# A change to a kernel

A Trainium2 kernel in raw Bass. Each change is traced through the code before it is run; then its result is given, and at the end why.

## The inputs

From the reference program:

~~~python
D_MODEL = 1024
BATCH = 1
SEQ = 1024
DEPTH = 2
DEC_BATCH = 8
DEC_SEQ = 1
PAST_LEN = 4096
PAGE_SIZE = 128
N_A_LAYERS = DEPTH // 2
N_B_LAYERS = DEPTH - N_A_LAYERS
HG_HEAD_K = 128
HG_HEADS = D_MODEL // HG_HEAD_K
HG_HEAD_V = D_MODEL // HG_HEADS
HG_KEY_DIM = HG_HEADS * HG_HEAD_K
HG_VAL_DIM = HG_HEADS * HG_HEAD_V
HG_CHUNK = 64
ATT_HEAD_DIM = 64
ATT_Q_HEADS = D_MODEL // ATT_HEAD_DIM
ATT_KV_HEADS = max(1, ATT_Q_HEADS // 8)
ATT_GROUP = ATT_Q_HEADS // ATT_KV_HEADS
ATT_Q_DIM = ATT_Q_HEADS * ATT_HEAD_DIM
WINDOW = 128
ATT_BLOCK = WINDOW
ROPE_THETA = 500000.0
ROT_DIM = ATT_HEAD_DIM // 4
NORM_EPS = 1e-6
MASK_VALUE = -1e30
kernel_name = 'yoco_hgrn2_swa_sink_decode_step'
F32 = jnp.float32
_drawn_inputs = setup_inputs
def setup_inputs(seed: int = 0) -> dict:
    key = jax.random.key(seed)
    ks = jax.random.split(key, 20)
    D = D_MODEL
    w_rows = min(WINDOW, PAST_LEN)
    a_in = 2 * HG_KEY_DIM + 2 * HG_VAL_DIM
    b_in = 2 * ATT_Q_DIM
    kv_out = 2 * ATT_KV_HEADS * ATT_HEAD_DIM
    nrm = jax.random.normal
    return {
        'x_prompt': nrm(ks[0], (BATCH, SEQ, D), F32),
        'x_sample': nrm(ks[1], (DEC_BATCH, DEC_SEQ, D), F32),
        'state_hgrn': 0.5 * nrm(ks[2], (N_A_LAYERS, DEC_BATCH, HG_HEADS, HG_HEAD_K, HG_HEAD_V), F32),
        'cache_k_win': nrm(ks[3], (DEC_BATCH, w_rows, ATT_KV_HEADS, ATT_HEAD_DIM), F32),
        'cache_v_win': nrm(ks[4], (DEC_BATCH, w_rows, ATT_KV_HEADS, ATT_HEAD_DIM), F32),
        'a_norm': 1.0 + 0.05 * nrm(ks[5], (N_A_LAYERS, D), F32),
        'a_w_in': nrm(ks[6], (N_A_LAYERS, D, a_in), F32) * D ** -0.5,
        'a_lb_logits': nrm(ks[7], (N_A_LAYERS, HG_KEY_DIM), F32),
        'a_gnorm': 1.0 + 0.05 * nrm(ks[8], (N_A_LAYERS, HG_HEAD_V), F32),
        'a_w_out': nrm(ks[9], (N_A_LAYERS, HG_VAL_DIM, D), F32) * HG_VAL_DIM ** -0.5,
        'kv_norm': 1.0 + 0.05 * nrm(ks[10], (D,), F32),
        'w_kv': nrm(ks[11], (D, kv_out), F32) * D ** -0.5,
        'b_norm': 1.0 + 0.05 * nrm(ks[12], (N_B_LAYERS, D), F32),
        'b_w_in': nrm(ks[13], (N_B_LAYERS, D, b_in), F32) * D ** -0.5,
        'b_sinks': nrm(ks[14], (N_B_LAYERS, ATT_Q_HEADS), F32),
        'b_w_out': nrm(ks[15], (N_B_LAYERS, ATT_Q_DIM, D), F32) * ATT_Q_DIM ** -0.5,
        'final_norm': 1.0 + 0.05 * nrm(ks[16], (D,), F32),
    }
def setup_inputs(seed=0):
    import zlib
    import numpy as np
    out = dict(_drawn_inputs(seed))
    spreads = {}
    factors = {'b_norm': 8.0, 'b_sinks': 8.0}
    for name, (base, spread) in spreads.items():
        noise = np.random.default_rng([zlib.crc32(name.encode()), seed]).standard_normal(out[name].shape)
        drawn = base * np.exp(spread * noise) if base else spread * noise
        out[name] = __import__('jax').numpy.asarray(drawn.astype(out[name].dtype))
    for name, factor in factors.items():
        out[name] = (out[name] * factor).astype(out[name].dtype)
    return out
~~~

## The kernel

This version passes the check below. Parts that the changes do not touch are left out, as marked.

~~~python
from contextlib import ExitStack
import concourse.bass as bass
from concourse import mybir
D = 1024
P = 128
KT = D // P
SEQ, DEC = 1024, 8
T = SEQ + DEC
NU = 3
TU = T // NU
TQ = T // 4
HEADS = 8
NC = SEQ // P
LEVELS = (1, 2, 4, 8, 16, 32, 64)
NL = len(LEVELS)
PIECES = ((1, 0), (2, 1), (2, 0), (3, 2), (3, 0), (3, 1))
# ... lines 17 to 30 left out
HK = KT // 2
NQ = 4 * NC
# ... lines 33 to 58 left out
        for m in range(HEADS - 1):
            slots[m + 1].append(("N", m, "act"))
    if it == HEADS + 1:
        slots[2].append(("N", HEADS - 1, "act"))
    return [g for s in slots for g in s]
GROUPS = [g for it in range(HEADS + 2) for g in turn_groups(it)]
GINDEX = {(name, r): i for i, (name, r, _) in enumerate(GROUPS)}
READ_COUNT = {}
for _who in ("act", "dve"):
    _n = 0
    for _g in GROUPS:
        if _g[2] == _who:
            _n += {"D": 2, "P": 3}.get(_g[0][0], 1)
            READ_COUNT[_g[0], _g[1]] = _n
NBANK_R = 5
def unit_bank(u):
    if u < 2 * NU:
        return u
    if u // NU == N_KV + 1:
        return (4, 5, 3)[u % NU]
    return u % (2 if NU * N_B2 <= u < NU * (N_BO + KT) else 3)
BEFORE = [max([v for v in range(u) if unit_bank(v) == unit_bank(u)], default=-1) for u in range(NU * NBLK)]
def gates_fill(s):
    return (36, 60, 90)[s + 3] if s < 0 else min(360, 90 + 270 * (s + 1) // 16)
def output_fill(s):
    return 18 * max(0, s - 15)
GATE_END = [min(s for s in range(-3, NQ) if gates_fill(s) >= 24 * (g + 1)) for g in range(NU * (HP - BG_FIRST))]
OUT_END = [min(s for s in range(NQ) if output_fill(s) >= 12 * (g + 1)) for g in range(NU * KT)]
SLOT = (2, 3, 4, 5, 0, 1, 6, 7)
def out_unit(f, i, m):
    return NU * N_BO + NU * KT * f + KT * i + m
def end_step(n):
    g = NU * (n - N_B2) + 2
    return -4 if g < 0 else GATE_END[g]
def half_step(h):
    if h < 6:
        return end_step(N_B2 + 2 + h // 2) + 1
    return h + 12 if h < KT else OUT_END[2 * KT + h - KT] + 1
def build(nc, ctx, ins, outs):
    fp32, fp32r, bf16, u8 = mybir.dt.float32, mybir.dt.float32r, mybir.dt.bfloat16, mybir.dt.uint8
    ALU, ACT = mybir.AluOpType, mybir.ActivationFunctionType
    AX = mybir.AxisListType
    x_d, w_d, gain_d, lbl_d, st_d, lmask_d, imask_d, ident_d, cs_d, amask_d, smask_d, sink_d, sinks_d, kc_d, vc_d, xt_d, xs_d = ins
    y_d, stp_d, sts_d, kwin_d, vwin_d = outs
    h1_d = nc.dram_tensor("h1_spill", [P, KT, T], fp32, kind="Internal").ap()
    vs_d = nc.dram_tensor("sample_values", [HEADS, P, DEC], fp32, kind="Internal").ap()
    rn_d = nc.dram_tensor("head_scales", [HEADS, 4, TQ], fp32, kind="Internal").ap()
    os_d = nc.dram_tensor("sample_outputs", [HEADS, DEC, P], fp32, kind="Internal").ap()
    sg_d = nc.dram_tensor("gate_spill", [P, HP, T], fp32, kind="Internal").ap()
    base = (nc.sbuf_base + 31) // 32 * 32
    at = [base]
    size = {fp32: 4, fp32r: 4, bf16: 2, u8: 1}
    def sb(name, shape, dt, cursor=at):
        n = size[dt]
        for s in shape[1:]:
            n *= s
# ... lines 115 to 119 left out
    XH, XL = sb("XH", [P, KT, T], fp32r), sb("XL", [P, KT, T], fp32r)
    AR = sb("AR", [P, KT, T], fp32r, [at[0]])
    A = sb("A", [P, KT, T], fp32)
# ... lines 123 to 168 left out
    VP = sb("VP", [P, NC, P], fp32, [rb_[0]])
    rb_[0] += 2 * 4 * NC * 192
    WXH, WXL = sb("WXH", [P, 2, HK, P], fp32r, [rb_[0]]), sb("WXL", [P, 2, HK, P], fp32r, [rb_[0] + 4 * T])
# ... lines 172 to 202 left out
    G = [ctx.enter_context(nc.psum_tensor(f"G{i}", [P, 512], fp32)) for i in range(3)]
    R = [ctx.enter_context(nc.psum_tensor(f"R{i}", [P, 512], fp32)) for i in range(NBANK_R)]
    U = [*G, *R[2:5]]
    RP = (R[3], R[4], R[0])
    def sem(name):
        return ctx.enter_context(nc.semaphore(name))
# ... lines 209 to 293 left out
    cache_in = sem("cache_in")
    d_qs = sem("d_qs")
    d_scores = sem("d_scores")
    d_copied = sem("d_copied")
    d_turned = sem("d_turned")
    d_max = sem("d_max")
    d_exp = sem("d_exp")
    d_prob = sem("d_prob")
    d_ptur = sem("d_ptur")
    d_pcop = sem("d_pcop")
    d_out = sem("d_out")
    d_done = sem("d_done")
    d_gated = sem("d_gated")
    sgd_in = sem("sgd_in")
    dve_small = sem("dve_small")
    gate_soft = sem("gate_soft")
    gate_log = sem("gate_log")
    gate_sig = sem("gate_sig")
    gate_silu = sem("gate_silu")
    sg_out = [sem(f"sg_out{i}") for i in range(NU)]
    sg_in = [sem(f"sg_in{i}") for i in range(2)]
    sc_done = sem("sc_done")
    sc_read = sem("sc_read")
    m_ready = sem("m_ready")
    p_exp = sem("p_exp")
    rd_done = sem("rd_done")
    p_done = sem("p_done")
    pt_done = sem("pt_done")
    pt_early = sem("pt_early")
    pt_late = sem("pt_late")
    pv_done = sem("pv_done")
    gated = sem("gated")
    raw_half = [sem(f"raw_half{i}") for i in range(6)]
    sq2_done = sem("sq2_done")
    sq2_added = sem("sq2_added")
    rb2_done = sem("rb2_done")
    tile_hi = sem("tile_hi")
    tile_lo = sem("tile_lo")
    slice_hi = sem("slice_hi")
    slice_lo = sem("slice_lo")
    dec_hi = sem("dec_hi")
    dec_lo = sem("dec_lo")
    y_done = sem("y_done")
    y_pool = sem("y_pool")
    y_gain = sem("y_gain")
    y_out = sem("y_out")
    h1_out = (h1_out0, h1_out1)
    x_in = [ctx.enter_context(nc.semaphore(f"x_in{k}")) for k in range(KT)]
    raw_in = (raw_in0, raw_in1, raw_in2)
    def lower(ap, h):
        return ap.rearrange("p (n two h) -> p n two h", two=2, h=h)[:, :, 0, :]
    def upper(ap, h):
        return ap.rearrange("p (n two h) -> p n two h", two=2, h=h)[:, :, 1, :]
    def seg(i):
        return slice(i * TU, (i + 1) * TU)
    def half(i):
        return slice(i * 512, (i + 1) * 512)
# ... lines 351 to 357 left out
    def bank(r, name):
        return R[GINDEX[name, r] % NBANK_R]
# ... lines 360 to 364 left out
        at = SEQ - (SEQ >> (l - 1))
        return FP[:, at + odd:at + (SEQ >> l):2]
    def diagonals(r):
        return A[:, r, 0:32 * NC].rearrange("p (c w) -> p c w", c=NC)
    def split_tile(r, l):
        if l == 1 or r == HEADS - 1:
            return QM[:]
        at = 32 * NC
        return A[:, r:r + 2, :].rearrange("p m t -> p (m t)")[:, at:at + 32 * PW].rearrange("p (b w) -> p b w", w=PW)
# ... lines 374 to 382 left out
        at = SEQ - (SEQ >> (l - 1))
# ... lines 384 to 386 left out
    def query(q):
        return divmod(q, NC)
# ... lines 389 to 392 left out
    def half_tile(t, extra, h):
        at = SLOT[h % KT]
        return t[:, at // 2, HK * (at % 2):HK * (at % 2) + HK] if at < 6 else extra[:, at - 6]
    def raw_tile(h):
        at = SLOT[h % 6]
        return WR[:, at // 2, HK * (at % 2):HK * (at % 2) + HK]
    def res_tile(u):
        return RES[u % 6 // 3][:, seg(u % 3)]
    def pair(t, q):
        p, nb = query(q)
        return t[:, 2 * p:2 * p + 2, nb * P:(nb + 1) * P]
    def turned(kb):
        return PT[:].rearrange("p u (b j v w) -> p b j v u w", b=2, j=2, v=2)[:, kb]
    def two_banks(q):
        return q >= Q_TWO and q % NC != 0
    block = ctx.enter_context(nc.Block())
    @block.sync
    def _(sp):
# ... lines 411 to 414 left out
        def load_half(h):
            sp.wait_ge(*lo_value(N_B2 + 2 + h // 2 if h < 6 else N_BO + h - 6))
            ks = slice(0, HK) if h < KT else slice(HK, KT)
            sp.dma_start(raw_tile(h), w_d[N_BO + h % KT][:, ks]).then_inc(raw_half[h % 6], 16)
        sp.dma_start(WR[:, 0, 0:2], w_d[0][:, 0:2]).then_inc(first_in[0], 16)
        for k in range(KT):
            sp.dma_start(A[:, k, :], x_d[:, k, :]).then_inc(x_in[k], 16)
# ... lines 422 to 455 left out
        def sample_outputs(p):
# ... lines 457 to 460 left out
            sp.dma_start(A[:, p, SEQ:T], os_d[p].rearrange("n e -> e n"), allow_slow_non_contiguous=True).then_inc(os_in, 16)
# ... lines 462 to 530 left out
        def store_gate(g):
            j, i = divmod(g, NU)
            sp.wait_ge(gate_silu, g + 1)
            sp.dma_start(sg_d[:, j, seg(i)], EV2[:, seg(i)]).then_inc(sg_out[i], 16)
# ... lines 535 to 549 left out
        def second_residual(u):
            i, m = divmod(u, KT)
            if u == 0:
                sp.wait_ge(d_done, 1)
                sp.wait_ge(h1_out0, 16 * HK)
                sp.wait_ge(h1_out1, 16 * HK)
            if u >= 6:
                sp.wait_ge(unit_read, out_unit(0, 0, 0) + u - 5)
            sp.dma_start(res_tile(u), h1_d[:, m, seg(i)]).then_inc(x_in[u % 6], 16)
        def store_output(i, m):
            sp.wait_ge(y_done, KT * i + m + 1)
            sp.dma_start(y_d[:, m, seg(i)], H1[:, m, seg(i)]).then_inc(y_out, 16)
        for s in range(-3, NQ + 1):
            if 0 <= s + 1 < NQ:
# ... lines 564 to 567 left out
            for h in range(6, 2 * KT):
                if half_step(h - 6) + 1 == s and s < NQ:
# ... lines 570 to 573 left out
            if s == 12:
                sp.dma_start(SGD[:, 0:HK], sg_d[:, 0:HK, SEQ:T]).then_inc(sgd_in, 16)
# ... lines 576 to 578 left out
            if s == 20:
                stored_gates(HP - 1)
                sp.dma_start(SGD[:, HK:HP], sg_d[:, HK:HP, SEQ:T]).then_inc(sgd_in, 16)
# ... lines 582 to 584 left out
        for h in range(6, 2 * KT):
            if half_step(h - 6) + 1 >= NQ:
# ... lines 587 to 593 left out
    def _(pool):
# ... lines 595 to 599 left out
        def rest_part(n):
            pool.wait_ge(hi_done, n + 1)
            nc.gpsimd.tensor_tensor(WL[:, n % 3], WR[:, n % 3], WH[:, n % 3].bitcast(fp32), ALU.subtract
# ... lines 603 to 620 left out
        def update_k(r, l):
# ... lines 622 to 625 left out
            elif l in (1, 3, 6) and copied(r):
                pool.wait_ge(k_copied, 3 * r + (1, 3, 6).index(l) + 1)
# ... lines 628 to 683 left out
        def gate_product(g):
            i = g % NU
            pool.wait_ge(gate_sig, g + 1)
            nc.gpsimd.tensor_tensor(EV2[:, seg(i)], EV2[:, seg(i)], EV[:, seg(i)], ALU.mult).then_inc(gate_silu, 1)
        def normalise(q):
            keys = slice(P if q % NC == 0 else 0, 2 * P)
# ... lines 690 to 705 left out
        def cut_slice(q):
            pool.wait_ge(slice_hi, q - 15)
            nc.gpsimd.tensor_tensor(pair(AR, q), pair(A, q), pair(XL, q).bitcast(fp32), ALU.subtract
                                    ).then_inc(slice_lo, 1)
        for s in range(-3, NQ + 1):
            if 0 <= s + 1 < NQ:
# ... lines 712 to 720 left out
        for i in range(NU):
            for m in range(KT if i < NU - 1 else KT - 1):
                u = KT * i + m
                pool.wait_ge(sq2_done, u + 1)
                if m == 0:
                    ins = nc.gpsimd.tensor_copy(SQA[:, seg(i)], SQ[:, u % 2])
                else:
                    pool.wait_ge(sq2_added, u)
                    ins = nc.gpsimd.tensor_tensor(SQA[:, seg(i)], SQA[:, seg(i)], SQ[:, u % 2], ALU.add)
                ins.then_inc(sq2_added, 1)
        pool.wait_ge(rb2_done, NU + 1)
        for m in range(6, KT):
            pool.wait_ge(y_gain, m - 5)
            nc.gpsimd.tensor_tensor(H1[:, m, seg(2)], H1[:, m, seg(2)], RB[:, seg(2)], ALU.mult).then_inc(y_pool, 1)
    @block.scalar
    def _(act):
# ... lines 737 to 810 left out
        def spread_diagonal(r):
            act.wait_ge(read_dve, READ_COUNT["P3", r])
            for v in range(4):
                rows = slice(32 * v, 32 * v + 32)
                ins = nc.scalar.activation(AT[rows, :, rows], diagonals(r)[rows], ACT.Copy)
            ins.then_inc(at_spread, 1)
        def copy_head(p):
            for name, cols in (("O0", half(0)), ("O1", half(1))):
                act.wait_ge(group_done, group_value(p, name))
                nc.scalar.activation(A[:, p, cols], bank(p, name)[:], ACT.Copy).then_inc(read_act, 1)
# ... lines 821 to 824 left out
        def square_head(m):
# ... lines 826 to 831 left out
            nc.scalar.activation(SQN[:], A[:, m, :], ACT.Square).then_inc(sqn_done, 1)
# ... lines 833 to 849 left out
        for k in range(KT):
            act.wait_ge(x_in[k], 16)
            nc.scalar.activation(XH[:, k, :], A[:, k, :], ACT.Copy, scale=gain[:, GAIN_A, k:k + 1]).then_inc(x_hi_act, 1)
# ... lines 853 to 875 left out
        for i in range(2):
            act.wait_ge(spread, i + 1)
            nc.scalar.activation(RB[:, half(i)], R[i][:], ACT.Copy).then_inc(rb_done, 1)
        act.wait_ge(spread, 3)
        nc.scalar.activation(RB[:, SEQ:T], R[0][:, 0:DEC], ACT.Copy).then_inc(rb_done, 1)
# ... lines 881 to 911 left out
        def cut_output(k):
            act.wait_ge(g_done, k + 1)
            nc.scalar.activation(GR[:, GAT[k], :], A[:, k, :], ACT.Copy).then_inc(cut_hi, 1)
# ... lines 915 to 940 left out
        def rms(turn):
            act.wait_ge(sums_done, turn)
            for i in range(NU):
                ins = nc.scalar.activation(RB[:, seg(i)], R[i][:, 0:TU], ACT.Ln, scale=1.0 / D, bias=eps[:])
            ins.then_inc(ln_done, 1)
            act.wait_ge(ln_done, turn)
            nc.scalar.activation(RB[:], RB[:], ACT.Exp, scale=-0.5).then_inc(rb1_done, 1)
        for m in range(KT):
            prepare(N_AO + m + 2)
            act.wait_ge(unit_read, NU * (N_AO + m) + 3)
            nc.scalar.activation(XL[:, m, :], H1[:, m, :], ACT.Copy).then_inc(cut_hi, 1)
# ... lines 952 to 957 left out
        for i in range(2):
            act.wait_ge(v_turned, i + 1)
            nc.scalar.activation(VP[:, 4 * i:4 * i + 4], R[3 + i][:].rearrange("p (c w) -> p c w", c=4), ACT.Copy
                                 ).then_inc(vp_done, 1)
        def gate_softplus(n, i):
# ... lines 963 to 966 left out
            chained(nc.scalar.activation(EV2[:, seg(i)], EV[:, seg(i)], ACT.Abs))
            chained(nc.scalar.activation(EV2[:, seg(i)], EV2[:, seg(i)], ACT.Exp, scale=-1.0))
            nc.scalar.activation(EV2[:, seg(i)], EV2[:, seg(i)], ACT.Ln, bias=1.0).then_inc(gate_soft, 1)
        def gate_exponential(g):
            act.wait_ge(gate_log, g + 1)
            nc.scalar.activation(EV2[:, seg(g % NU)], EV2[:, seg(g % NU)], ACT.Exp).then_inc(gate_sig, 1)
# ... lines 973 to 978 left out
        for j in range(HP):
            for i in range(NU):
# ... lines 981 to 985 left out
                nc.scalar.activation(KE[:, seg(i)], G[i][:, 0:TU], ACT.Copy).then_inc(q_raw, 1)
        def exponentials(q):
            keys = slice(P if q % NC == 0 else 0, 2 * P)
# ... lines 989 to 992 left out
                                     scale=-1.0, accum_out=sm[:, 2, i:i + 1])
            act.wait_ge(m_ready, q + 1)
            nc.scalar.activation(sm[:, 3, :], sm[:, 1, :], ACT.Exp).then_inc(p_exp, 1)
        def copy_early(q):
            keys = slice(256 if q % NC == 0 else 0, 512)
            act.wait_ge(pt_done, q + 1)
            if q:
                act.wait_ge(pv_done, q)
            nc.scalar.activation(PT[:, 0, keys], R[2][:, keys], ACT.Copy).then_inc(pt_early, 1)
        def cut_slice(q):
            act.wait_ge(gated, q + 1)
            act.wait_ge(unit_done, NU * N_BO)
            nc.scalar.activation(pair(XL, q), pair(A, q), ACT.Copy).then_inc(slice_hi, 1)
        for s in range(-3, NQ + 1):
            if 0 <= s < NQ:
                copy_early(s)
            if s >= 17:
                cut_slice(s - 1)
            for n in range(N_B2 + 2, N_BO):
                if end_step(n - 3) + 1 == s:
                    prepare(n)
            for h in range(2 * KT):
                if half_step(h) == s:
                    prepare_half(h)
            if s == 5:
                act.wait_ge(d_max, 1)
                nc.scalar.activation(SSN[:], SSN[:], ACT.Exp, bias=dsm[:, 1:2], accum_out=dsm[:, 3:4])
                nc.scalar.activation(dsm[:, 4:5], dsm[:, 2:3], ACT.Exp).then_inc(d_exp, 1)
            if 15 <= s < 18:
                i = s - 15
                act.wait_ge(unit_done, NU * (N_BO - 1) + i + 1)
                act.wait_ge(gated, (11, 14, 16)[i])
                act.wait_ge(d_gated, 1)
                nc.scalar.activation(XL[:, 0:HK, seg(i)], A[:, 0:HK, seg(i)], ACT.Copy).then_inc(tile_hi, 1)
            if s == 22:
                act.wait_ge(d_gated, 2)
                nc.scalar.activation(XL[:, HK:HP, SEQ:T], A[:, HK:HP, SEQ:T], ACT.Copy).then_inc(dec_hi, 1)
            for g in range(NU * (HP - BG_FIRST)):
                if GATE_END[g] + 2 == s:
                    gate_exponential(NU * BG_FIRST + g)
            for g in range(NU * (HP - BG_FIRST)):
                if GATE_END[g] + 1 == s:
                    gate_softplus(N_B2 + g // NU, g % NU)
            if 0 <= s + 2 < NQ:
                exponentials(s + 2)
        for h in range(KT, 2 * KT):
            if half_step(h) > NQ:
                prepare_half(h)
        def rms_segment(i):
            act.wait_ge(sums_done, i + 2)
            nc.scalar.activation(RB[:, seg(i)], R[i][:, 0:TU], ACT.Ln, scale=1.0 / D, bias=eps[:]).then_inc(ln_done, 1)
            act.wait_ge(ln_done, i + 2)
            act.wait_ge(gated, NQ)
            nc.scalar.activation(RP[i][:, 0:TU], RB[:, seg(i)], ACT.Exp, scale=-0.5).then_inc(rb2_done, 1)
            if i == NU - 1:
                act.wait_ge(rb2_done, NU)
                nc.scalar.activation(RB[:, seg(i)], RB[:, seg(i)], ACT.Exp, scale=-0.5).then_inc(rb2_done, 1)
        for i in range(NU):
            for m in range(KT):
# ... lines 1052 to 1055 left out
                nc.scalar.activation(SQ[:, u % 2], H1[:, m, seg(i)], ACT.Square).then_inc(sq2_done, 1)
                if i == 2 and m >= 6:
                    act.wait_ge(sq2_done, u + 1)
                    nc.scalar.activation(H1[:, m, seg(i)], H1[:, m, seg(i)], ACT.Copy, scale=gain[:, GAIN_F, m:m + 1]
# ... lines 1060 to 1063 left out
        for m in range(6, KT):
            act.wait_ge(y_pool, m - 5)
            act.dma_start(y_d[:, m, seg(2)], H1[:, m, seg(2)]).then_inc(y_out, 16)
    @block.vector
    def _(dve):
        def rest_part(n):
            dve.wait_ge(hi_done, n + 1)
            nc.vector.tensor_tensor(WL[:, n % 3], WR[:, n % 3], WH[:, n % 3].bitcast(fp32), ALU.subtract
                                    ).then_inc(lo_dve, 1)
        def prepare_half(h):
            dve.wait_ge(hi_done, N_BO + h + 1)
            nc.vector.tensor_tensor(half_tile(WL, WXL, h), raw_tile(h), half_tile(WH, WXH, h).bitcast(fp32), ALU.subtract
                                    ).then_inc(lo_dve, 1)
        def evacuate(u, i, dst):
            dve.wait_ge(unit_done, u + 1)
            nc.vector.tensor_tensor(dst[:, seg(i)], U[unit_bank(u)][:, 0:TU], RB[:, seg(i)], ALU.mult).then_inc(unit_read, 1)
# ... lines 1080 to 1090 left out
        def merge_pair(r, l):
# ... lines 1092 to 1095 left out
            to = quarters(A[:, r, 0:32 * NC], l)
# ... lines 1097 to 1100 left out
        def copy_level(r, l):
# ... lines 1102 to 1107 left out
            for first in range(0, P, 2 * h):
                for odd in range(2):
                    rows = slice(first + h * odd, first + h * odd + h)
                    ins = nc.vector.tensor_copy(at[first:first + h, :, odd, first + h:first + 2 * h],
                                                data[rows, :, odd, first // 2:first // 2 + h])
# ... lines 1113 to 1192 left out
        def apply_norm(m):
            dve.wait_ge(rn_in, 16 * (m + 1))
            nc.vector.scalar_tensor_tensor(A[:, m, :], A[:, m, :], gain[:, GAIN_O, m:m + 1], RN[:], ALU.mult, ALU.mult
                                           ).then_inc(norm_done, 1)
        def apply_gate(m):
# ... lines 1198 to 1201 left out
            nc.vector.tensor_tensor(A[:, m, :], A[:, m, :], SG[m % 2][:], ALU.mult).then_inc(g_done, 1)
        nc.vector.memset(ones[:], 1.0).then_inc(setup_dve, 1)
        for b in R:
# ... lines 1205 to 1208 left out
        for k in range(KT):
            g = gain[:, GAIN_A, k:k + 1]
            dve.wait_ge(x_hi_act, k + 1)
            nc.vector.scalar_tensor_tensor(XL[:, k, :], A[:, k, :], g, XH[:, k, :].bitcast(fp32), ALU.mult, ALU.subtract
                                           ).then_inc(x_lo, 1)
        dve.wait_ge(lbl_in, 16)
        nc.vector.tensor_tensor(lbw[:, 1], lbw[:, 0], lbw[:, 0], ALU.subtract).then_inc(setup_dve, 1)
        for i in range(NU):
            dve.wait_ge(unit_done, i + 1)
            nc.vector.tensor_copy(RAWF[:, seg(i)], U[unit_bank(i)][:, 0:TU]).then_inc(unit_read, 1)
# ... lines 1219 to 1229 left out
        nc.vector.tensor_tensor(lb2[:, :, 0], lbw[:, 3], lbw[:, 3], ALU.subtract).then_inc(lb_done, 1)
# ... lines 1231 to 1297 left out
        def cut_output(k):
            dve.wait_ge(cut_hi, k + 1)
            nc.vector.tensor_tensor(AR[:, k, :], A[:, k, :], GR[:, GAT[k], :].bitcast(fp32), ALU.subtract).then_inc(cut_lo, 1)
# ... lines 1301 to 1328 left out
        def add_residual(m, i):
# ... lines 1330 to 1332 left out
            nc.vector.tensor_tensor(H1[:, m, seg(i)], G[i][:, 0:TU], RESO[m % 2][:, seg(i)], ALU.add
                                    ).then_inc(unit_read, 1)
        def cut_stream(m):
# ... lines 1336 to 1338 left out
            nc.vector.tensor_tensor(XH[:, m, :], H1[:, m, :], XL[:, m, :].bitcast(fp32), ALU.subtract
# ... lines 1340 to 1350 left out
        for b in R[0:2]:
# ... lines 1352 to 1369 left out
        def gate_raw2(n, i):
# ... lines 1371 to 1375 left out
            nc.vector.tensor_tensor(EV[:, seg(i)], G[unit_bank(u)][:, 0:TU], RB[:, seg(i)], ALU.mult
                                    ).then_inc(unit_read, 1)
        def gate_minimum(g):
            i = g % NU
            dve.wait_ge(gate_soft, g + 1)
            nc.vector.scalar_tensor_tensor(EV2[:, seg(i)], EV[:, seg(i)], 0.0, EV2[:, seg(i)], ALU.min, ALU.subtract
                                           ).then_inc(gate_log, 1)
        for j in range(BG_FIRST):
            for i in range(NU):
# ... lines 1385 to 1387 left out
                if j == 0 and i == 0:
                    dve.wait_ge(v_turned, 3)
                    nc.vector.tensor_copy(VN[:], R[2][0:DEC, 0:P]).then_inc(vn_done, 1)
# ... lines 1391 to 1395 left out
        for j in range(HP):
            for i in range(NU):
# ... lines 1398 to 1400 left out
                nc.vector.tensor_tensor(A[:, j, seg(i)], G[i][:, 0:TU], CS[:, 0, seg(i)], ALU.mult).then_inc(unit_read, 1)
# ... lines 1402 to 1408 left out
            nc.vector.tensor_tensor(A[:, j, :], A[:, j, :], KE2[:], ALU.add).then_inc(q_rot, 1)
        dve.wait_ge(q_rot, HP)
        def minima(q):
            keys = slice(P if q % NC == 0 else 0, 2 * P)
            sm = small[:, q % 2]
            h = 4 * (q // NC)
            if q >= 2:
                dve.wait_ge(pt_done, q - 1)
            for jj in range(2):
                dve.wait_ge(sc_done, 2 * q + 2)
                for v in range(2):
                    i = 2 * jj + v
                    ps = R[v][:, 2 * P * jj:2 * P * (jj + 1)]
                    ins = nc.vector.tensor_tensor_reduce(
                        out=SP_[q % 2][:, i, keys], in0=ps[:, keys], in1=amask[:, keys], scale=1.0,
                        scalar=sink[:, h + i:h + i + 1], op0=ALU.add, op1=ALU.min, accum_out=sm[:, 0, i:i + 1])
                ins.then_inc(sc_read, 1)
            dve.wait_ge(sc_read, 2 * q + 2)
            nc.vector.tensor_tensor(sm[:, 1, :], sm[:, 0, :], sink[:, h:h + 4], ALU.subtract).then_inc(m_ready, 1)
# ... lines 1428 to 1432 left out
        def copy_late(q):
            keys = slice(256 if q % NC == 0 else 0, 512)
            dve.wait_ge(pt_done, q + 1)
            if q:
                dve.wait_ge(pv_done, q)
            nc.vector.tensor_copy(PT[:, 1, keys], R[3][:, keys]).then_inc(pt_late, 1)
        def gate_output(q):
            dve.wait_ge(pv_done, q + 1)
            dve.wait_ge(sg_in[q % 2], 16 * (q // 2 + 1))
            if two_banks(q):
                for u in range(2):
                    part = slice(64 * u, 64 * u + 64)
                    ins = nc.vector.tensor_tensor(pair(A, q)[:, :, part], (R[4], G[2])[u][:, 0:P].rearrange(
                        "p (j w) -> p j w", j=2), SGR[:, q % 2, :, part], ALU.mult)
                ins.then_inc(gated, 1)
                return
            nc.vector.tensor_tensor(pair(A, q), R[4][:, 0:2 * P].rearrange("p (j w) -> p j w", j=2), SGR[:, q % 2],
                                    ALU.mult).then_inc(gated, 1)
        def first_half(t):
            u = out_unit(0, 0, 0) + t
            i, m = divmod(t, KT)
            dve.wait_ge(unit_done, u + 1)
            dve.wait_ge(x_in[t % 6], 16 * (t // 6 + 2))
            nc.vector.tensor_tensor(H1[:, m, seg(i)], G[unit_bank(u)][:, 0:TU], res_tile(t), ALU.add
                                    ).then_inc(unit_read, 1)
        def second_half(i, m):
            u = out_unit(1, i, m)
            dve.wait_ge(unit_done, u + 1)
            nc.vector.tensor_tensor(H1[:, m, seg(i)], G[unit_bank(u)][:, 0:TU], H1[:, m, seg(i)], ALU.add
                                    ).then_inc(unit_read, 1)
        def outputs(i, m):
            dve.wait_ge(rb2_done, i + 1)
            nc.vector.scalar_tensor_tensor(H1[:, m, seg(i)], H1[:, m, seg(i)], gain[:, GAIN_F, m:m + 1], RP[i][:, 0:TU],
                                           ALU.mult, ALU.mult).then_inc(y_done, 1)
        def sample_gates(a, b, turn):
            dve.wait_ge(sgd_in, 16 * turn)
            dve.wait_ge(d_done, 1)
            nc.vector.tensor_tensor(A[:, a:b, SEQ:T], A[:, a:b, SEQ:T], SGD[:, a:b], ALU.mult).then_inc(d_gated, 1)
        for s in range(-3, NQ + 1):
            if 0 <= s + 1 < NQ:
                denominators(s + 1)
            if 0 <= s - 1:
                gate_output(s - 1)
            if 0 <= s < NQ:
                copy_late(s)
            if 0 <= s + 2 < NQ:
                minima(s + 2)
            for g in range(NU * (HP - BG_FIRST)):
                if GATE_END[g] == s:
                    gate_raw2(N_B2 + g // NU, g % NU)
            for g in range(NU * (HP - BG_FIRST)):
                if GATE_END[g] + 1 == s:
                    gate_minimum(NU * BG_FIRST + g)
            for n in range(N_B2 + 2, N_BO):
                if end_step(n - 3) + 1 == s:
                    prepare(n)
            for h in range(2 * KT):
                if half_step(h) == s:
                    prepare_half(h)
            for t in range(NU * KT):
                if OUT_END[t] == s:
                    first_half(t)
            if s == -3:
                chained(nc.vector.memset(QS[:], 0.0))
                nc.vector.tensor_copy(QS[0:64, :, 0, :], A[0:64, :, SEQ:T].rearrange("p j b -> p b j"))
                nc.vector.tensor_copy(QS[64:P, :, 1, :], A[64:P, :, SEQ:T].rearrange("p j b -> p b j")
                                      ).then_inc(d_qs, 1)
            if s == 2:
                dve.wait_ge(d_scores, 1)
                nc.vector.tensor_copy(SST[:], G[2][:, 0:P])
                nc.vector.tensor_tensor(SSN[:, P:], G[2][:, P:P + DEC], smask[:], ALU.add).then_inc(d_copied, 1)
            if s == 4:
                dve.wait_ge(d_turned, 1)
                chained(nc.vector.tensor_copy(SSN[:, 0:P], G[2][:, 2 * P:3 * P]))
                chained(nc.vector.reduce_max(dsm[:, 0:1], SSN[:], AX.X))
                chained(nc.vector.tensor_tensor(dsm[:, 0:1], dsm[:, 0:1], sinks[:], ALU.max))
                chained(nc.vector.tensor_scalar(dsm[:, 1:2], dsm[:, 0:1], -1.0, None, ALU.mult))
                nc.vector.tensor_tensor(dsm[:, 2:3], dsm[:, 1:2], sinks[:], ALU.add).then_inc(d_max, 1)
            if s == 6:
                dve.wait_ge(d_exp, 1)
                chained(nc.vector.tensor_tensor(dsm[:, 3:4], dsm[:, 3:4], dsm[:, 4:5], ALU.add))
                chained(nc.vector.reciprocal(dsm[:, 4:5], dsm[:, 3:4]))
                nc.vector.tensor_scalar(SSN[:], SSN[:], dsm[:, 4:5], None, ALU.mult).then_inc(d_prob, 1)
            if s == 8:
                dve.wait_ge(d_ptur, 1)
                nc.vector.tensor_copy(PST[:], G[2][:, 0:P])
                nc.vector.tensor_copy(PSN[:], G[2][0:DEC, P:2 * P]).then_inc(d_pcop, 1)
            if s == 10:
                dve.wait_ge(d_out, 1)
                res = G[2][:, 2 * P:3 * P].rearrange("p (b v j) -> p b v j", b=DEC, v=2)
                nc.vector.tensor_copy(A[0:64, :, SEQ:T].rearrange("p j b -> p b j"), res[0:64, :, 0, :])
                nc.vector.tensor_copy(A[64:P, :, SEQ:T].rearrange("p j b -> p b j"), res[64:P, :, 1, :]
                                      ).then_inc(d_done, 1)
            if s == 14:
                sample_gates(0, HK, 1)
            if 15 <= s < 18:
                i = s - 15
                dve.wait_ge(tile_hi, i + 1)
                nc.vector.tensor_tensor(AR[:, 0:HK, seg(i)], A[:, 0:HK, seg(i)], XL[:, 0:HK, seg(i)].bitcast(fp32),
                                        ALU.subtract).then_inc(tile_lo, 1)
            if s == 21:
                sample_gates(HK, HP, 2)
            if s == 22:
                dve.wait_ge(dec_hi, 1)
                nc.vector.tensor_tensor(AR[:, HK:HP, SEQ:T], A[:, HK:HP, SEQ:T], XL[:, HK:HP, SEQ:T].bitcast(fp32),
                                        ALU.subtract).then_inc(dec_lo, 1)
        for h in range(KT, 2 * KT):
            if half_step(h) > NQ:
                prepare_half(h)
        for i in range(NU):
            for m in range(KT):
                second_half(i, m)
                if i and m >= 3:
                    outputs(i - 1, m - 3)
            if i:
                for m in range(KT - 3, KT):
                    outputs(i - 1, m)
        for m in range(6):
            outputs(2, m)
    @block.tensor
    def _(pe):
        def streams(n, k):
            if n < N_AO:
                return XH[:, k, :], XL[:, k, :]
            if n < N_KV:
                return GR[:, GAT[k], :], AR[:, k, :]
            return XL[:, k, :], XH[:, k, :]
        def start_unit(n, i):
# ... lines 1561 to 1568 left out
        def product(n, i, k, p):
            xh, xl = streams(n, k)
            w, x = ((WH, xh), (WH, xl), (WL, xh))[p]
            return nc.tensor.matmul(U[unit_bank(NU * n + i)][:, 0:TU], w[:, n % 3, k, :], x[:, seg(i)],
# ... lines 1573 to 1601 left out
        def transposed(r, name, src):
            b = [open_group(r, f"{name}{i}") for i in range(2)]
            for c in range(NC):
                for i in range(2):
                    rows = slice(64 * i, 64 * i + 64)
                    ins = nc.tensor.transpose(b[i][:, 64 * c:64 * c + 64], src[rows, c * P:(c + 1) * P], ident[rows, rows])
# ... lines 1608 to 1690 left out
        def spread_scale():
            pe.wait_ge(rstd_done, 1)
            pe.wait_ge(masks_in, 16 * 3)
            for c in range(NC):
                ins = nc.tensor.matmul(R[c // 4][:, (c % 4) * P:(c % 4 + 1) * P], RSTD[:, c:c + 1].broadcast_to([P, P]),
# ... lines 1696 to 1699 left out
            nc.tensor.matmul(R[0][:, 0:DEC], RSTD[0:DEC, NC:NC + 1].broadcast_to([DEC, P]), ident[0:DEC, 0:DEC],
                             start=True, stop=True).then_inc(spread, 1)
        pe.wait_ge(setup_dve, 1)
        for _ in range(WARM):
            nc.tensor.matmul(G[2][:, 0:P], ones[:], ones[:], start=True, stop=True)
# ... lines 1705 to 1770 left out
        def chase(n, ready, done, sums=None):
# ... lines 1772 to 1782 left out
        def stream_sums():
            pe.wait_ge(sq1_added, KT)
            for i in range(NU):
                ins = nc.tensor.matmul(R[i][:, 0:TU], ones[:], SQA1[:, seg(i)], start=True, stop=True)
# ... lines 1787 to 1794 left out
        for i in range(2):
            for c in range(4):
                ins = nc.tensor.transpose(R[3 + i][:, c * P:(c + 1) * P], RES[0][:, (4 * i + c) * P:(4 * i + c + 1) * P],
# ... lines 1798 to 1800 left out
        nc.tensor.transpose(R[2][0:DEC, 0:P], RES[0][:, SEQ:T], ident[:]).then_inc(v_turned, 1)
# ... lines 1802 to 1805 left out
        def scores(q):
            p, nb = query(q)
            keys = slice(P if nb == 0 else 0, 2 * P)
            tok = slice((nb - 1) * P + keys.start, (nb + 1) * P)
            if q:
                pe.wait_ge(sc_read, 2 * q)
            else:
                pe.wait_ge(q_rot, HP)
                pe.wait_ge(kb_done, 1)
            for jj in range(2):
                for v in range(2):
                    rows = slice(64 * v, 64 * v + 64)
                    if nb == 0:
                        ins = nc.tensor.matmul(R[v][:, 2 * P * jj + P:2 * P * (jj + 1)], pair(A, q)[rows, jj],
                                               KNEG[rows, tok], start=True, stop=True)
                        continue
                    for u in range(0, P, 64):
                        ins = nc.tensor.matmul(R[v][u:u + 64, 2 * P * jj + u:2 * P * jj + u + 192],
                                               pair(A, q)[rows, jj, u:u + 64],
                                               KNEG[rows, tok.start + u:tok.start + u + 192], start=True, stop=True)
                ins.then_inc(sc_done, 1)
        def turn(q):
            pe.wait_ge(p_done, q + 1)
            if q:
                pe.wait_ge(pt_early, q)
                pe.wait_ge(pt_late, q)
            for kb in key_blocks(q):
                for i in range(4):
                    for u in range(2):
                        rows, cols = slice(64 * u, 64 * u + 64), slice(256 * kb + 64 * i, 256 * kb + 64 * i + 64)
                        ins = nc.tensor.transpose(R[2 + u][:, cols], SP_[q % 2][rows, i, kb * P:(kb + 1) * P],
                                                  ident[rows, rows])
            ins.then_inc(pt_done, 1)
        def values(q):
            p, nb = query(q)
            pe.wait_ge(pt_early, q + 1)
            pe.wait_ge(pt_late, q + 1)
            if q:
                pe.wait_ge(gated, q)
            blocks = key_blocks(q)
# ... lines 1846 to 1862 stand in the diff
                for v in range(2):
                    rows = slice(64 * v, 64 * v + 64)
                    ins = nc.tensor.matmul(R[4][rows, 0:2 * P].rearrange("p (j u w) -> p j u w", j=2, u=2),
                                           VP[:, nb - 1 + kb, rows], turned(kb)[:, :, v], start=(kb == blocks[0]), stop=(kb == 1))
            ins.then_inc(pv_done, 1)
        def gates_part(a, b):
            for t in range(a, b):
                g, w = divmod(t, 24)
                n, i = N_B2 + g // NU, g % NU
                if w == 0:
                    start_unit(n, i)
                ins = product(n, i, w // 3, w % 3)
                if w == 23:
                    ins.then_inc(unit_done, 1)
        def output_product(f, i, m, w):
            u, h = out_unit(f, i, m), KT * f + m
            k, p = divmod(w, 3)
            if w == 0:
                pe.wait_ge(*lo_value(N_BO + h))
                pe.wait_ge(unit_read, BEFORE[u] + 1)
            wh, wl = half_tile(WH, WXH, h), half_tile(WL, WXL, h)
            xh, xl = XL[:, HK * f + k, seg(i)], AR[:, HK * f + k, seg(i)]
            wt, x = ((wh, xh), (wh, xl), (wl, xh))[p]
            return nc.tensor.matmul(G[unit_bank(u)][:, 0:TU], wt[:, k, :], x, start=(w == 0), stop=(w == 11))
        def output_part(a, b):
            for t in range(a, b):
                g, w = divmod(t, 12)
                i, m = divmod(g, KT)
                if m == 0 and w == 0:
                    pe.wait_ge(tile_lo, i + 1)
                ins = output_product(0, i, m, w)
                if w == 11:
                    ins.then_inc(unit_done, 1)
        def segment_sums(i):
            last = i == NU - 1
            pe.wait_ge(sq2_added, KT * (i + 1) - last)
            ins = nc.tensor.matmul(R[i][:, 0:TU], ones[:], SQA[:, seg(i)], start=True, stop=not last)
            if last:
                pe.wait_ge(sq2_done, KT * (i + 1))
                ins = nc.tensor.matmul(R[i][:, 0:TU], ones[:], SQ[:, (KT * i + KT - 1) % 2], start=False, stop=True)
            ins.then_inc(sums_done, 1)
        for s in range(-3, NQ):
            if s >= 1:
                values(s - 1)
            if s >= 0:
                turn(s)
            if s == 0:
                pe.wait_ge(vp_done, 2)
            if 0 <= s + 2 < NQ:
                scores(s + 2)
            if s < 16:
                gates_part(gates_fill(s - 1) if s > -3 else 0, gates_fill(s))
            else:
                output_part(output_fill(s - 1), output_fill(s))
            if s == 1:
                pe.wait_ge(d_qs, 1)
                pe.wait_ge(cache_in, 32)
                pe.wait_ge(unit_read, NU * N_B2)
                for b in range(DEC):
                    nc.tensor.matmul(G[2][:, 16 * b:16 * b + 16], RES[0][:, b * P:(b + 1) * P],
                                     QS[:, b].rearrange("p v j -> p (v j)"), start=True, stop=True)
                nc.tensor.matmul(G[2][:, P:P + DEC], QS[:].rearrange("p b v j -> p (b v j)"), KSN[:], start=True,
                                 stop=True).then_inc(d_scores, 1)
            if s == 3:
                pe.wait_ge(d_copied, 1)
                pe.wait_ge(vn_done, 1)
                nc.tensor.transpose(G[2][:, 2 * P:3 * P], SST[:], ident[:]).then_inc(d_turned, 1)
            if s == 7:
                pe.wait_ge(d_prob, 1)
                nc.tensor.transpose(G[2][:, 0:P], SSN[:, 0:P], ident[:])
                nc.tensor.transpose(G[2][0:DEC, P:2 * P], SSN[:, P:], ident[:]).then_inc(d_ptur, 1)
            if s == 9:
                pe.wait_ge(d_pcop, 1)
                nc.tensor.matmul(G[2][:, 2 * P:3 * P], VN[:], PSN[:], start=True, stop=False)
                for b in range(DEC):
                    cols = slice(2 * P + 16 * b, 2 * P + 16 * b + 16)
                    pc = slice(16 * b, 16 * b + 16)
                    ins = nc.tensor.matmul(G[2][:, cols], RES[1][:, b * P:(b + 1) * P], PST[:, pc], start=False,
                                           stop=(b == DEC - 1))
                ins.then_inc(d_out, 1)
        values(NQ - 1)
        pe.wait_ge(dec_lo, 1)
        for i, ready in enumerate((11, 14, 16)):
            pe.wait_ge(slice_lo, ready)
            for m in range(KT):
                if i == 0 and m == 2:
                    pe.wait_ge(gated, NQ)
                for w in range(12):
                    ins = output_product(1, i, m, w)
                ins.then_inc(unit_done, 1)
                if i and m == 2:
                    segment_sums(i - 1)
        segment_sums(2)
def kernel(**inputs):
    import numpy as np
    from concourse import bacc
    from concourse.bass_utils import run_bass_kernel_spmd
    f = np.float32
    v = {k: np.asarray(a) for k, a in inputs.items()}
    def features_first(a):
        return a.reshape(KT, P, -1).transpose(1, 0, 2)
    x = np.concatenate([v["x_prompt"][0], v["x_sample"][:, 0]], 0).T
    pair = np.arange(16).reshape(2, HP).T.reshape(-1)
    qcols = (pair[:, None] * 64 + np.arange(64)).reshape(-1)
    def blocks(w):
        return w.reshape(KT, P, -1, P).transpose(2, 1, 0, 3)
    wa, wb = v["a_w_in"][0], v["b_w_in"][0]
    heads = np.stack([blocks(wa[:, c * D:(c + 1) * D]) for c in (1, 0, 2)], 1).reshape(3 * HEADS, P, KT, P)
    bg = blocks(wb[:, D:][:, qcols])
# ... lines 1972 to 1977 left out
    row = tok % 32
    lmask = [row[:, None] == 2 * np.arange(16)[None]]
    for h in (2, 8):
# ... lines 1981 to 1983 left out
        parts = lmask[-(32 // (4 * h)) * len(PIECES):]
        lmask += parts * (NC - 1)
# ... lines 1986 to 2012 left out
    ins = [nc.dram_tensor(k, a.shape, mybir.dt.from_np(a.dtype), kind="ExternalInput").ap() for k, a in arrays.items()]
# ... lines 2014 to 2021 left out
~~~

## The check

Each version is built for the chip and then run in the instruction-level simulator with its race detector on. The run must end, and the outputs must be finite and agree with the reference within bounds. A version can fail by a data race, a semaphore race, a deadlock, NaN or inf, wrong values, a read of memory that it has not written, or a refusal by the build. The simulator fills memory that was never written with NaN and refuses most reads of bytes that still belong to an earlier tile. The race detector takes semaphore waits and drains, with what follows from them, as order. Queue order serves between TensorE's matmuls and transposes, except in the row-tile case below; on another engine it does not order a compute instruction's write after an earlier compute instruction's read, whatever the distance. It also counts as data races, when nothing orders them, two engines on one PSUM bank and 32-partition quadrant, reads included; two matmuls from different row tiles of one tiling mode into one bank and quadrant; and two Pool instructions in which different Q7 cores both read or both write the same 16 partitions, the cores being counted from each operand's start partition. A wait on an engine's compute instruction covers its earlier compute instructions. Most reads of SBUF or PSUM bytes last written under another tensor's name are refused, padding included.

## Change 1, to the kernel above

~~~diff
--- before.py
+++ after.py
@@ -1846,17 +1846,14 @@
             if two_banks(q):
                 if q == Q_TWO:
                     pe.wait_ge(d_done, 1)
-                for near in range(2):
-                    for u in range(2):
-                        kb = u ^ near
-                        ks = slice(64 * kb ^ 64, (64 * kb ^ 64) + 64) if near else slice(0, P)
+                for n, parts in enumerate((((0, 0), (0, 1)), ((1, 0), (1, 1)), ((0, 1), (1, 0)))):
+                    for u, (kb, kh) in enumerate(parts):
+                        ks = slice(64 * kh, 64 * kh + 64)
                         for v in range(2):
                             rows = slice(64 * v, 64 * v + 64)
                             ins = nc.tensor.matmul(
                                 (R[4], G[2])[u][rows, 0:P].rearrange("p (j w) -> p j w", j=2),
-                                VP[ks, nb - 1 + kb, rows],
-                                turned(kb)[ks, :, v, u],
-                                start=not near, stop=bool(near))
+                                VP[ks, nb - 1 + kb, rows], turned(kb)[ks, :, v, u], start=(n == 0), stop=(n == 2))
                 ins.then_inc(pv_done, 1)
                 return
             for kb in blocks:
~~~

### Trace

1. The diff has one hunk, in `values(q)` under `two_banks(q)`. Each `v` formerly had four matmuls: for u=0,1 one with all 128 key rows (`start`), then one with 64 rows (`stop`). Now it has six, all with 64 rows, in rounds n=0,1,2. Touched are operands `VP` and `PT` (through `turned`), banks `R[4]` (u=0) and `G[2]` (u=1), and the start/stop flags. The wait on `d_done` and the single `pv_done` increment stay.

2. Do the sums cover the same terms? The old u=0 form took kb=0 rows 0:128, then kb=1 with `64*1 ^ 64` = 0, so rows 0:64. The new u=0 form takes (0,0), (1,0), (0,1): kb=0 rows 0:64, kb=1 rows 0:64, kb=0 rows 64:128. The set is equal.
For u=1 the old form took kb=1 rows 0:128 and kb=0 rows 64:128. The new form takes (0,1), (1,1), (1,0): kb=0 rows 64:128, kb=1 rows 64:128, kb=1 rows 0:64. The set is equal again, so only the rounding order moves.

3. Do the flags hold? In `R[4]`, output rows `64v:64v+64`, the group starts at n=0 and stops at n=2. The two `v` halves lie in quadrants 0-1 and 2-3. The Trainium skill, on the PSUM page, makes `first_mm` clear the bank only over the quadrants written, so v=1's start leaves v=0's bits alone. `G[2]` is another bank. In issue order the flags are sound: overwrite, add, add.

4. Shapes: `VP[ks, nb - 1 + kb, rows]` is 64 partitions by 64 columns. `turned(kb)[ks, :, v, u]` is 64 partitions by j=2, w=64, that is 128 columns, and the output view is 64 x 2 x 64. Both operands use the same `ks`, starting at partition 0 or 64, which is a legal tile position. Every byte read was already read before: `VP` after `vp_done`, `PT` after `pt_early` and `pt_late` at q+1. Those waits are still ahead of the branch.

5. Which array tiles do the matmuls use? K=64 and M=64 give tile position (64*kh, 64*v). For v=0 the issue order is:
n=0: row tile 0 to `R[4]` rows 0:64; row tile 64 to `G[2]` rows 0:64.
n=1: row tile 0 to `R[4]`; row tile 64 to `G[2]`.
n=2: row tile 64 to `R[4]`; row tile 0 to `G[2]`.
v=1 has the same pattern on output rows 64:128.

6. Is the n=1 to n=2 step ordered? n=1, u=0, v=0 writes `R[4]` quadrants 0-1 from row tile 0. n=2, u=0, v=0 writes the same bank and quadrants, the same 128 columns, from row tile 64. Both are 64-row by 64-column tiles of one tiling mode. Three other matmuls stand between them: u=0 v=1, u=1 v=0, u=1 v=1. All have the same tile size, and none carries a semaphore increment that PE waits for. The only increment is `ins.then_inc(pv_done, 1)` after the last matmul.
The Trainium skill's PSUM page says that two TensorE writes from different row tiles of one tiling mode into one bank and quadrant raise the collision, and that software must synchronise them. The check likewise excepts row tiles from queue order. The TensorE page's statement that matmuls complete in program order does not license concurrent writes to a bank, so it does not close this.

7. Did the old code meet the same thing? There `R[4]` got a 128-row matmul, then a 64-row one at row tile 0. `G[2]` got a 128-row one, then row tile 64. Within a bank the two accesses had different row sizes, hence different tiling modes, and each bank saw only one 64-row tile. The new code lacks that separation: each bank receives both row tiles in one mode.

8. Is the pattern avoided by neighbours? `scores` sends rows `64*v` to `R[v]`, and `turn` sends rows `64*u` to `R[2 + u]`, so each row tile has its own bank. The pair in step 6 is new here.

9. Other orders: `gate_output(q)` waits for `pv_done` at q+1 and the next `values` waits for `gated` at q, so DVE reads of `R[4]` and `G[2]` remain separated from the writes. Counts are unchanged, so no deadlock arises. Between queries `gated` orders the banks. `Q_TWO` is defined in left-out lines, but the final queries in the branch suffice once it is taken.

10. Weighing: the values, flags, bounds and semaphores hold. The n=1 and n=2 matmuls into `R[4]`, and likewise into `G[2]`, come from row tiles 0 and 64 with nothing ordering them, at the first `two_banks` query, on every schedule. The forecast is a PSUM bank race reported by the detector.

Verdict before the run: it fails with a data race (chance of passing: 5 in 100).

### Result

The version failed with a data race.

~~~text
PsumBankConflict: PSUM bank conflict (core 0): PE WRITE(R4) and the earlier PE WRITE(R4) both use PSUM bank 7, partitions 0-31, and nothing orders them: the earlier instruction is PE instruction #5985 and engine PE is only synchronized with PE instructions through #5955. PSUM collision: two Tensor Engine matmuls from different row tiles (stationary operands at SBUF partitions 0 and 64, tiling mode 64x64) write the same PSUM bank quadrant (partitions 0-63 and 0-63) without ordering. The PE array runs different row tiles of one tiling mode concurrently; on trn2 this is NRT error 1004 (PSUM_COLLISION) at 4 or more fp32 columns per matmul and silently wrong sums at 1-2 columns.
Prior Instruction I-12022 :  PE Matmult out=[dt.float32@R4_set:[[512, 64], [1, 128]]] in=[dt.float32@PT_100_set+256:[[1024, 64], [128, 2], [1, 64]], dt.float32@VP_91_set+384:[[1024, 64], [1, 64]]] start_tensor_calc=False stop_tensor_calc=False tile_size=(64, 64) tile_position=(0, 0) 
Current Instruction I-12026 :  PE Matmult out=[dt.float32@R4_set:[[512, 64], [1, 128]]] in=[dt.float32@PT_100_set+65536:[[1024, 64], [128, 2], [1, 64]], dt.float32@VP_91_set+65792:[[1024, 64], [1, 64]]] start_tensor_calc=False stop_tensor_calc=True tile_size=(64, 64) tile_position=(64, 0) 
~~~

## Trying a fix

Step 6 found it: PE I-12022 (round n=1, position (0, 0)) and I-12026 (n=2, position (64, 0)) both write `R4`, bank 7, in mode 64x64. The repair must order round 2 after round 1 on PE; a semaphore wait serves `G[2]` too.

~~~diff
--- before.py
+++ after.py
@@ -323,4 +323,5 @@
     pt_late = sem("pt_late")
     pv_done = sem("pv_done")
+    pv_near = sem("pv_near")
     gated = sem("gated")
     raw_half = [sem(f"raw_half{i}") for i in range(6)]
@@ -1848,4 +1849,7 @@
                     pe.wait_ge(d_done, 1)
                 for n, parts in enumerate((((0, 0), (0, 1)), ((1, 0), (1, 1)), ((0, 1), (1, 0)))):
+                    if n == 2:
+                        ins.then_inc(pv_near, 1)
+                        pe.wait_ge(pv_near, sum(two_banks(t) for t in range(q + 1)))
                     for u, (kb, kh) in enumerate(parts):
                         ks = slice(64 * kh, 64 * kh + 64)
~~~

The increment sits on the last matmul of round 1, so the wait covers every earlier write to both banks before the row tiles swap. `values` runs once per query in ascending order, so the sum equals the increments issued and PE cannot wait for a later one. Between queries `gated` already orders the banks. The remaining risks are the total of semaphores, partly in left-out lines, and an accumulation group spanning two row tiles; both look small. Chance of passing: 91 in 100.

The patched version passed the check.

The pass confirms that ordering round 2 behind round 1 cures the fault; the patched version was not run on a chip. The single wait serves `R[4]` and `G[2]`, and both `v` halves, all of which swap row tiles. All six 64-row matmuls per `v` stay. The patch gives up the overlap across the swap, since PE waits there with no other work placed between. The semaphore total rested on left-out lines, and the build accepted it.

## Why change 1 failed

The deciding rule is stated by the failing message and by the Trainium skill's PSUM page: two TensorE writes from different row tiles of one tiling mode may not reach one bank and quadrant unsynchronised. The old code put only one 64-row tile in each bank, beside a 128-row matmul.

A chip is exposed too: that page reports error 1004 at four or more columns. Whether these two matmuls overlap in time there was not run.

The trace in hindsight. Step 6 decided it: it named the pair that the message reports, with the three matmuls between, and set aside program-order completion as no licence, which the message bears out. The term sets in step 2, the tile positions in step 5 and the old code's separation in step 7 recount correctly. Step 10's "at the first `two_banks` query" follows from the code, since every such query issues the pair; which query is the first rests on the left-out `Q_TWO`. The like pair in `G[2]` follows from the code, but the message does not name it. Step 9 gives the count of the next wait one too low, since `values(q + 1)` waits for `gated` at q+1, but the order that it draws holds. That order between queries also served the patched version, which passed with a wait inside each query only.

To carry over. When matmuls of one tiling mode use more than one row tile, list the row tile of each write per PSUM bank and quadrant, and look for an order through a semaphore wait or an explicit drain wherever the row tile changes within a bank and quadrant.
